# A change to a kernel

A Trainium2 kernel in raw Bass. Each change is traced through the code before it is run; then its result is given, and at the end why.

## The inputs

From the reference program:

~~~python
D_MODEL = 1024
BATCH = 1
SEQ = 2048
DEPTH = 1
CHUNK = 64
Q_BLOCK = 128
EPS = 1e-6
NEG_INF = -1e30
ATT_HEADS = 8
ATT_KV_HEADS = 2
ATT_HEAD_DIM = 64
ATT_Q_WIDTH = ATT_HEADS * ATT_HEAD_DIM
ATT_KV_WIDTH = ATT_KV_HEADS * ATT_HEAD_DIM
IDX_HEADS = 8
IDX_DIM = 32
TOPK_MAX = 256
ROPE_THETA = 500000.0
ROPE_FRACTION = 4
MLSTM_HEADS = 4
MLSTM_HEAD_DIM = 128
MLSTM_WIDTH = MLSTM_HEADS * MLSTM_HEAD_DIM
CONV_WIDTH = 4
N_GROUPS = 4
EXPERTS_PER_GROUP = 8
N_EXPERTS = N_GROUPS * EXPERTS_PER_GROUP
TOP_K_EXPERTS = 2
D_EXPERT = 512
MOE_BLOCK = 128
SPLIT_SIZES = (ATT_Q_WIDTH, ATT_KV_WIDTH, ATT_KV_WIDTH,
               IDX_HEADS * IDX_DIM, IDX_DIM, IDX_HEADS,
               MLSTM_WIDTH, MLSTM_WIDTH, MLSTM_WIDTH, MLSTM_WIDTH,
               MLSTM_HEADS, MLSTM_HEADS,
               D_MODEL, D_MODEL)
D_IN_PROJ = sum(SPLIT_SIZES)
kernel_name = 'hybrid_dsa_mlstm_hmoe_block'
~~~

The reference program's inputs, by name, type and shape:

~~~text
x: float32 [1, 2048, 1024]
positions: int32 [1, 2048]
g_norm_mix: float32 [1, 1024]
w_in: float32 [1, 1024, 5168]
g_q_att: float32 [1, 64]
g_k_att: float32 [1, 64]
w_conv_mlstm: float32 [1, 4, 1024]
b_conv_mlstm: float32 [1, 1024]
b_igate: float32 [1, 4]
b_fgate: float32 [1, 4]
g_norm_mlstm_out: float32 [1, 512]
w_proj_att: float32 [1, 512, 1024]
w_proj_mlstm: float32 [1, 512, 1024]
w_out: float32 [1, 1024, 1024]
g_norm_moe: float32 [1, 1024]
w_router_group: float32 [1, 1024, 4]
b_router_group: float32 [1, 4]
w_router_expert: float32 [1, 1024, 32]
b_router_expert: float32 [1, 32]
w_exp_gate: float32 [1, 32, 1024, 512]
w_exp_up: float32 [1, 32, 1024, 512]
w_exp_down: float32 [1, 32, 512, 1024]
~~~

## The kernel

This version passes the check below. Parts that the changes do not touch are left out, as marked.

~~~python
from contextlib import ExitStack
import concourse.bass as bass
from concourse import mybir
import numpy as np
F32 = mybir.dt.float32
F32R = mybir.dt.float32r
BF16 = mybir.dt.bfloat16
I32 = mybir.dt.int32
U32 = mybir.dt.uint32
ALU = mybir.AluOpType
ACT = mybir.ActivationFunctionType
AX = mybir.AxisListType
P = 128
SEQ, DM = 2048, 1024
NT = SEQ // P
# ... lines 16 to 20 left out
AH, AKV, AD = 8, 2, 64
# ... lines 22 to 24 left out
MH, MD = 4, 128
NG, EG, DE = 4, 8, 512
NE = NG * EG
# ... lines 28 to 35 left out
NBLK = 63
SLOTS = NBLK * P
START = 1
PRIMED = 16
USED, LAST, EMPTY = NBLK + 2, NBLK + 3, NBLK + 4
class Steps:
    def __init__(self, eng, sem):
        self.eng, self.sem, self.done, self.at, self.k = eng, sem, 0, 0, 0
    def __call__(self, ins):
        ins.then_inc(self.sem, 1)
        self.k += 1
        self.eng.wait_ge(self.sem, self.at + (self.done + self.k))
# ... lines 48 to 51 left out
        self.done, self.at, self.k = self.done + trips * per, 0, 0
class Prog:
# ... lines 54 to 57 left out
    def sw_sem(self, name, primed=False):
        s = self.nc.alloc_semaphore(name)
        if primed:
            row = self.dram(name + "_row", (P, NT), I32)
            self.nc.gpsimd.dma_start(row, self.i["positions"]).then_inc(s, PRIMED)
            self.nc.gpsimd.wait_ge(s, PRIMED)
        return s
    def semaphores(self, c, prefix="", from_start=""):
        nc, held, first = self.nc, [], from_start.split()
        def release():
            nc.clear_and_free_semaphores(held)
            nc.all_engine_barrier()
        def sem(name):
            held.append(nc.alloc_semaphore(prefix + name))
            if name in first:
                nc.gpsimd.sem_inc(held[-1], START)
            return held[-1]
        c.callback(release)
        return sem
    def dram(self, name, shape, dt=F32):
        kw = {} if self.kind == "Internal" else {"kind": self.kind}
        self.d[name] = self.nc.dram_tensor(name, shape, dt, **kw).ap()
        return self.d[name]
def hold(eng, held):
    eng.sem_inc(held, 1)
def identity(nc, pool, tile, sem):
    nc.gpsimd.memset(tile, 0.0).then_inc(sem, 1)
    pool.wait_ge(sem, 1)
    nc.gpsimd.affine_select(out=tile, in_=tile, compare_op=ALU.not_equal, fill=1.0, base=0,
                            pattern=[[-1, P]], channel_multiplier=1).then_inc(sem, 1)
def rope_freqs():
    return [float(np.float32(np.float64(ROPE_THETA) ** (-2.0 * j / 16))) for j in range(8)]
def merge_branches(pg):
# ... lines 91 to 93 left out
    with ExitStack() as c:
        sb = lambda n, s, d=F32: c.enter_context(nc.sbuf_tensor("b_" + n, s, d))
        sem = pg.semaphores(c, "b_", "wl")
# ... lines 97 to 102 left out
        y_in = [sem(f"y{k}") for k in range(4)]
        w_in = [sem(f"w{b}") for b in range(2)]
        g_in = [sem(f"g{b}") for b in range(2)]
        st = [pg.sw_sem(f"merge_stored{b}", primed=True) for b in range(2)]
        y_h, y_l, wh_ok, wl_ok, mm, sg_ok, a_ok, o_ok = (sem(n) for n in ("yh", "yl", "wh", "wl", "mm", "sg", "a", "o"))
        yr = gt[:, :, :, :].rearrange("p a b n -> p (a b n)").rearrange("p (k n) -> p k n", n=SEQ)
        FREE, FREE_MM = 2, 3
        block = c.enter_context(nc.Block())
# ... lines 111 to 119 left out
        def _(sp):
            for k in range(8):
                if k >= 2:
                    sp.wait_ge(y_l, k - 1)
                src = pg.d["y_attT" if k < 4 else "y_mlT"]
                sp.dma_start(yr[:, k % 2, :], src[:, k % 4, :]).then_inc(y_in[k % 4], 16)
            sp.wait_ge(y_l, 8)
            def weights(m, b, t):
                sp.wait_ge(wl_ok, 2 * t + START)
                for k, name in ((0, "w_proj_att"), (1, "w_proj_mlstm")):
                    sp.dma_start(raw[:, b, 4 * k:4 * k + 4, :],
                                 i[name].rearrange("(k p) (t n) -> t p k n", p=P, n=P)[bass.ds(m % KT, 1)].rearrange("o p k n -> (o p) k n")
                                 ).then_inc(w_in[b], 16)
            def gates(m, b, t):
                for s in range(2):
                    sp.wait_ge(o_ok, 2 * m + (s + 1))
                    for k in range(2):
                        sp.dma_start(gt[:, s, k, :], pg.d["projT"][bass.ds(C_GA + k * DM + m * P, P), s * HS:(s + 1) * HS]
                                     ).then_inc(g_in[s], 16)
            tiles(sp, weights, gates)
        @block.scalar
        def _(act):
            for k in range(8):
                act.wait_ge(y_in[k % 4], 16 * (k // 4 + 1))
                nc.scalar.copy(y_hi[:, k, :], yr[:, k % 2, :]).then_inc(y_h, 1)
            def weights(m, b, t):
                act.wait_ge(w_in[b], 32 * t + 32)
                act.wait_ge(mm, 4 * t + (2 * b + 1))
                nc.scalar.copy(w_hi[:, b, :, :], raw[:, b, :, :]).then_inc(wh_ok, 1)
            def gates(m, b, t):
                for s in range(2):
                    act.wait_ge(g_in[s], 32 * m + 32)
                    nc.scalar.activation(gt[:, s, :, :], gt[:, s, :, :], ACT.Sigmoid).then_inc(sg_ok, 1)
            tiles(act, weights, gates)
        @block.vector
        def _(dve):
            dve.sem_inc(o_ok, FREE)
            dve.sem_inc(a_ok, FREE)
            for k in range(8):
                dve.wait_ge(y_h, k + 1)
                nc.vector.tensor_tensor(y_lo[:, k, :], yr[:, k % 2, :], y_hi[:, k, :].bitcast(F32), ALU.subtract).then_inc(y_l, 1)
            def weights(m, b, t):
                dve.wait_ge(wh_ok, m + 1)
                nc.vector.tensor_tensor(w_lo[:, b, :, :], raw[:, b, :, :], w_hi[:, b, :, :].bitcast(F32), ALU.subtract).then_inc(wl_ok, 1)
            def merge(m, b, t):
                for s in range(2):
                    dve.wait_ge(sg_ok, 2 * m + s + 1)
                    dve.wait_ge(mm, 2 * m + (s + 1 + FREE_MM))
                    nc.vector.tensor_tensor(gt[:, s, :, :], ps[:, s, :, :], gt[:, s, :, :], ALU.mult).then_inc(a_ok, 1)
                    dve.wait_ge(a_ok, 2 * m + (s + 1 + FREE))
                    dve.wait_ge(st[s], 16 * m + PRIMED)
                    nc.vector.tensor_tensor(o[:, s, :], gt[:, s, 0, :], gt[:, s, 1, :], ALU.add).then_inc(o_ok, 1)
            tiles(dve, weights, merge)
        @block.tensor
        def _(pe):
            pe.sem_inc(mm, FREE_MM)
            pe.wait_ge(y_l, 8)
            with pe.Fori(0, KT // 2) as t:
                for b in range(2):
                    m = 2 * t + b
                    pe.wait_ge(wl_ok, m + 1 + START)
                    for s in range(2):
                        pe.wait_ge(a_ok, 2 * m + (s + 1))
                        for br in range(2):
                            for k in range(4 * br, 4 * br + 4):
                                for r, (w, y) in enumerate(((w_hi, y_hi), (w_hi, y_lo), (w_lo, y_hi))):
                                    for q in range(2):
                                        at = s * HS + q * 512
                                        last = nc.tensor.matmul(ps[:, s, br, q * 512:(q + 1) * 512], w[:, b, k, :], y[:, k, at:at + 512],
                                                                start=(k == 4 * br and r == 0), stop=(k == 4 * br + 3 and r == 2))
                        last.then_inc(mm, 1)
        @block.gpsimd
        def _(pool):
            with pool.Fori(0, KT) as m:
                for s in range(2):
                    pool.wait_ge(o_ok, 2 * m + (s + 1 + FREE))
                    pool.dma_start(m_d[bass.ds(m, 1), :, s * HS:(s + 1) * HS].rearrange("o p n -> (o p) n"), o[:, s, :]).then_inc(st[s], 16)
            for s in range(2):
# ... lines 198 to 204 stand in the diff
        sb = lambda n, s, d=F32: c.enter_context(nc.sbuf_tensor("o_" + n, s, d))
        sem = pg.semaphores(c, "o_", "lg_ok lg_ps ml xn_ok xt_ok")
        raw = sb("raw", [P, 2, DM])
        w_hi, w_lo = sb("w_hi", [P, KT, DM], F32R), sb("w_lo", [P, KT, DM], F32R)
        M = sb("m", [P, 2, KT, P])
        m_hi, m_lo = sb("m_hi", [P, 2, KT, P], F32R), sb("m_lo", [P, 2, KT, P], F32R)
        X, XN, XT, SQ = sb("x", [P, 2, DM]), sb("xn", [P, 2, DM]), sb("xT", [P, 2, KT, P]), sb("sq", [P, DM])
        G = sb("gain", [P, DM])
# ... lines 213 to 216 left out
        ps = c.enter_context(nc.psum_tensor("o_ps", [P, 2, DM], F32))
        pt = c.enter_context(nc.psum_tensor("o_pt", [P, KT, P], F32))
        pr = c.enter_context(nc.psum_tensor("o_pr", [P, 2, 512], F32))
        w_in = [sem(f"w{b}") for b in range(2)]
        m_in = [sem(f"m{b}") for b in range(2)]
        x_in = [sem(f"x{b}") for b in range(2)]
        st1 = [pg.sw_sem(f"x1_stored{b}", primed=True) for b in range(2)]
        held = sem("held")
        stn = [pg.sw_sem(f"xn_stored{b}") for b in range(2)]
        (consts, setup, wh, wl, mh, ml, mm, x1_ok, sq_ok, rt_ok, rs_ok, xn_ok, tr, xt_ok, lg_ps, lg_ok, lg_st) = (sem(n) for n in (
            "consts", "setup", "wh", "wl", "mh", "ml", "mm", "x1_ok", "sq_ok", "rt_ok", "rs_ok", "xn_ok", "tr", "xt_ok", "lg_ps", "lg_ok", "lg_st"))
        block = c.enter_context(nc.Block())
        @block.sync
        def _(sp):
# ... lines 231 to 234 left out
            sp.dma_start(G[:, :], i["g_norm_moe"].partition_broadcast(P)).then_inc(consts, 16)
            sp.dma_start(WR[:, :, 0:NG], i["w_router_group"].rearrange("(k p) n -> p k n", p=P)).then_inc(consts, 16)
            sp.dma_start(WR[:, :, NG:NR], i["w_router_expert"].rearrange("(k p) n -> p k n", p=P)).then_inc(consts, 16)
            with sp.Fori(0, NT // 2) as t:
                for b in range(2):
                    n = 2 * t + b
                    sp.wait_ge(ml, 2 * t + START)
                    sp.dma_start(M[:, b, :, :], pg.d["mergedT"][:, :, bass.ds(n * P, P)].rearrange("k p n -> p k n")).then_inc(m_in[b], 16)
                for b in range(2):
# ... lines 244 to 246 left out
                    sp.wait_ge(st1[b], 16 * t + PRIMED)
                    sp.dma_start(X[:, b, :], i["x"][bass.ds(n * P, P), :]).then_inc(x_in[b], 16)
# ... lines 249 to 252 left out
        def _(pool):
            identity(nc, pool, IDN[:, :], setup)
            nc.gpsimd.memset(eps[:, :], EPS).then_inc(setup, 1)
            with pool.Fori(0, NT // 2) as t:
                for b in range(2):
                    rows = bass.ds((2 * t + b) * P, P)
                    pool.wait_ge(x1_ok, 2 * t + b + 1)
                    pool.dma_start(x1_d[rows, :], X[:, b, :]).then_inc(st1[b], 16)
                    pool.wait_ge(xn_ok, 2 * t + b + 1 + START)
                    hold(pool, held)
                    pool.dma_start(xn_d[rows, :], XN[:, b, :]).then_inc(stn[b], 16)
            for b in range(2):
                pool.wait_ge(st1[b], 8 * NT + PRIMED)
                pool.wait_ge(stn[b], 8 * NT)
        @block.scalar
        def _(act):
            for k in range(KT):
                act.wait_ge(w_in[k % 2], 16 * (k // 2 + 1))
                nc.scalar.copy(w_hi[:, k, :], raw[:, k % 2, :]).then_inc(wh, 1)
            act.wait_ge(setup, 3)
            def transposed(t):
                for b in range(2):
# ... lines 275 to 277 left out
                    nc.scalar.copy(XT[:, b, :, :], pt[:, :, :]).then_inc(xt_ok, 1)
            def pair(t, router):
                for b in range(2):
# ... lines 281 to 283 left out
                    nc.scalar.copy(m_hi[:, b, :, :], M[:, b, :, :]).then_inc(mh, 1)
                if router:
                    transposed(t - 1)
                for b in range(2):
# ... lines 288 to 291 left out
                    nc.scalar.activation(SQ[:, :], X[:, b, :], ACT.Square, accum_out=ss[:, b:b + 1]).then_inc(sq_ok, 1)
                    act.wait_ge(sq_ok, n + 1)
                    nc.scalar.activation(rt[:, b:b + 1], ss[:, b:b + 1], ACT.Sqrt, bias=eps[:, :], scale=1.0 / DM).then_inc(rt_ok, 1)
# ... lines 295 to 299 left out
        def _(dve):
# ... lines 301 to 303 left out
            dve.wait_ge(consts, 48)
            def logits(t):
                for b in range(2):
                    n = 2 * t + b
                    dve.wait_ge(lg_ps, n + 1 + START)
                    nc.vector.tensor_copy(LG[:, bass.ds(n, 1), :], pr[:, b:b + 1, 0:NR]).then_inc(lg_ok, 1)
            def pair(t, router):
# ... lines 311 to 314 left out
                for b in range(2):
                    n = 2 * t + b
                    dve.wait_ge(mm, n + 1)
                    dve.wait_ge(x_in[b], 16 * t + 16)
                    nc.vector.tensor_tensor(X[:, b, :], ps[:, b, :], X[:, b, :], ALU.add).then_inc(x1_ok, 1)
# ... lines 320 to 335 left out
        def _(pe):
            pe.wait_ge(wl, KT)
            pe.wait_ge(setup, 2)
            pe.wait_ge(consts, 48)
# ... lines 340 to 365 left out
                product(t)
                router(t - 1)
            router(NT // 2 - 1)
# ... lines 369 to 377 stand in the diff
        sem = pg.semaphores(c, "r_")
        LG, BI = sb("lg", [P, NT, NR]), sb("bias", [P, 1, NR])
        gm, gs, ge = sb("gm", [P, NT, 1]), sb("gs", [P, NT, 1]), sb("ge", [P, NT, NG])
# ... lines 381 to 385 left out
        GA = sb("ga", [P, 2, NT])
        OH = sb("oh", [P, 2, NT, NE])
        OB = sb("ob", [P, NT, NE], BF16)
        lt, ones = sb("lt", [P, P], BF16), sb("ones", [P, P], BF16)
        rank, tot = sb("rank", [P, NT, NE]), sb("tot", [P, NT, NE])
# ... lines 391 to 403 stand in the diff
        sc = pg.sw_sem("tokens_scattered")
        block = c.enter_context(nc.Block())
        @block.sync
        def _(sp):
            sp.dma_start(LG[:, :, :], pg.d["router_logits"]).then_inc(loads, 16)
# ... lines 409 to 425 stand in the diff
            nc.gpsimd.iota(bki[:, :, 0], [[1, NBLK]], base=0, channel_multiplier=0).then_inc(setup, 1)
            pool.wait_ge(setup, 1)
            nc.gpsimd.affine_select(out=lt[:, :], in_=lt[:, :], compare_op=ALU.is_gt, fill=0.0, base=0,
                                    pattern=[[1, P]], channel_multiplier=-1).then_inc(setup, 1)
            pool.wait_ge(out_ok, 1)
            pool.wait_ge(zst, 16)
# ... lines 432 to 438 stand in the diff
            act.wait_ge(ex_in, 1)
            nc.scalar.activation(ge[:, :, :], ge[:, :, :], ACT.Exp).then_inc(ex_ok, 1)
            act.wait_ge(ex_in, 2)
            nc.scalar.activation(ex[:, :, :], df[:, :, :], ACT.Exp).then_inc(ex_ok, 1)
        @block.vector
        def _(dve):
# ... lines 445 to 453 left out
            def first_max(x, m, hot, pri, w):
                n = x.shape[2]
                s(v.tensor_reduce(m[:, :, 0], x, AX.X, ALU.max))
                s(v.tensor_tensor(pri, x, m.broadcast_to([P, NT, n]), ALU.is_equal))
                s(v.tensor_tensor(pri, pri, w.broadcast_to([P, NT, n]), ALU.mult))
                s(v.tensor_reduce(mt[:, :, 0], pri, AX.X, ALU.max))
# ... lines 460 to 474 left out
            s(v.tensor_tensor(GA[:, 1, :], GA[:, 0, :], ex[:, :, 0], ALU.mult))
# ... lines 476 to 481 left out
            v.tensor_copy(rank[:, :, :], ps[:, 0, :].rearrange("p (t e) -> p t e", e=NE))
            s(v.tensor_copy(tot[:, :, :], ps[:, 1, :].rearrange("p (t e) -> p t e", e=NE)))
# ... lines 484 to 487 left out
            s(v.tensor_scalar(nb[:, :], cum[:, NT, :], float(P - 1), 1.0 / P, ALU.add, ALU.mult))
            s(v.tensor_scalar(nb[:, :], nb[:, :], -0.498, MAGIC, ALU.add, ALU.add))
            s(v.tensor_scalar(nb[:, :], nb[:, :], MAGIC, None, ALU.subtract))
            s(v.tensor_tensor_scan(be[:, :], nb[:, :], nb[:, :], 0.0, ALU.add, ALU.bypass))
            s(v.tensor_tensor(bs[:, 0, :], be[:, :], nb[:, :], ALU.subtract))
            s(v.tensor_scalar(bs[:, 0, :], bs[:, 0, :], float(P), None, ALU.mult))
            s(v.tensor_tensor(rank[:, :, :], rank[:, :, :], bs[:, :, :].broadcast_to([P, NT, NE]), ALU.add))
# ... lines 495 to 497 left out
            s(v.tensor_reduce(SLf[:, :, :], T2[:, :, :, :], AX.X, ALU.add))
            s(v.tensor_scalar(BLf[:, :, :], SLf[:, :, :], 1.0 / P, -0.498, ALU.mult, ALU.add))
            s(v.tensor_scalar(BLf[:, :, :], BLf[:, :, :], MAGIC, MAGIC, ALU.add, ALU.subtract))
# ... lines 501 to 506 stand in the diff
            v.memset(ei[:, NBLK:USED], NE - 1)
# ... lines 508 to 514 stand in the diff
            pe.wait_ge(pe_in, 1)
            nc.tensor.matmul(ps[:, 0, :], lt[:, :], OB[:, :, :].rearrange("p t e -> p (t e)"), start=True, stop=True)
# ... lines 517 to 523 stand in the diff
        sb = lambda n, s, d=F32: c.enter_context(nc.sbuf_tensor("e_" + n, s, d))
# ... lines 525 to 532 stand in the diff
        Y = sb("y", [P, DM])
        BE = sb("be", [1, EMPTY + 1], I32)
        Z = sb("zeros", [P, DM])
        IDN = sb("ident", [P, P])
        psX = c.enter_context(nc.psum_tensor("e_pX", [P, KT, P], F32))
        psG = c.enter_context(nc.psum_tensor("e_pG", [P, 2, DE], F32))
        psH = c.enter_context(nc.psum_tensor("e_pH", [P, KH, P], F32))
        psY = c.enter_context(nc.psum_tensor("e_pY", [P, DM], F32))
        w_in = [sem(f"w{u}") for u in range(NU)]
        held, z_st = sem("held"), sem("zeros_stored")
        EARLY = KT - 2
# ... lines 544 to 550 stand in the diff
        def blocks_in_use(eng):
            eng.wait_ge(be_in, 16)
            return (eng.value_load(BE[0:1, USED:USED + 1], min_val=2 * NT, max_val=NBLK),
                    eng.value_load(BE[0:1, LAST:LAST + 1], min_val=2 * NT - 1, max_val=NBLK - 1))
        @block.sync
        def _(sp):
# ... lines 557 to 563 stand in the diff
                        sp.wait_ge(gl, last * KT + (u + 1))
                        hold(sp, held)
                    sp.dma_start(raw[:, u, 0:DE], wg[bass.ds(e, 1), u * P:(u + 1) * P, :].rearrange("o p n -> (o p) n"), **cond).then_inc(w_in[u], 16)
                    sp.dma_start(raw[:, u, DE:2 * DE], wu[bass.ds(e, 1), u * P:(u + 1) * P, :].rearrange("o p n -> (o p) n"), **cond).then_inc(w_in[u], 16)
            def load_down(e, cond, last=None):
                for k in range(KH):
                    if last is not None:
                        sp.wait_ge(dl, last * KH + (k + 1))
                        hold(sp, held)
                    sp.dma_start(raw[:, KT + k, :], wd[bass.ds(e, 1), k * P:(k + 1) * P, :].rearrange("o p n -> (o p) n"), **cond).then_inc(w_in[KT + k], 16)
            def expert(n):
                return sp.value_load(BE[0:1, bass.ds(n, 1)], min_val=0, max_val=NE - 1)
            e0, e1 = expert(0), expert(1)
            load_gate_up(e0, {})
            load_down(e0, {})
            load_gate_up(e1, dict(cond=e1 != e0), 0)
            with sp.Fori(1, NBLK) as n:
                with sp.If(n < used):
# ... lines 582 to 592 stand in the diff
            for k in range(KH):
                sp.wait_ge(w_in[KT + k], 16 * used)
                hold(sp, held)
        @block.gpsimd
        def _(pool):
# ... lines 598 to 615 stand in the diff
            pool.wait_ge(x_in, 16)
            gather(1, 1)
            with pool.Fori(0, NBLK // 2) as t:
                for b in range(2):
                    n = 2 * t + b + 1
                    with pool.If(n < used):
                        pool.wait_ge(x_in, 16 * n + 16)
                        pool.wait_ge(xt_ps, n)
                        indices(n + 1, b)
                        gather(n + 1, b)
                        store(n - 1)
            store(end)
            pool.wait_ge(x_in, 16 * used + 16)
            pool.wait_ge(y_st, 16 * used + PRIMED)
        @block.tensor
        def _(pe):
            used, end = blocks_in_use(pe)
            pe.wait_ge(setup, 2)
            def rows_t(n, b):
                pe.wait_ge(x_in, 16 * n + 16)
                pe.wait_ge(xl_ok, n)
                for k in range(KT):
                    last = nc.tensor.transpose(psX[:, k, :], XG[:, b, k * P:(k + 1) * P], IDN[:, :])
# ... lines 639 to 654 left out
            def down(n):
                pe.wait_ge(hl_ok, n + 1)
                pe.wait_ge(ya_ok, n + START)
                pe.wait_ge(yv_ok, n + START)
# ... lines 659 to 679 left out
        def _(act):
            used, end = blocks_in_use(act)
            def rows(n):
                act.wait_ge(xt_ps, n + 1)
                act.wait_ge(gu_ps, n * KT)
                nc.scalar.copy(x_hi[:, :, :], psX[:, :, :]).then_inc(xh_ok, 1)
            def gate_up_weights(n, lo, hi, first=False):
                for u in range(lo, hi):
# ... lines 688 to 690 left out
                    nc.scalar.copy(w_hi[:, u, :], raw[:, u, :]).then_inc(gh, 1)
# ... lines 692 to 695 left out
            def down_operands(n):
                act.wait_ge(ht_ps, n + 1)
                act.wait_ge(y_ps, n + START)
                nc.scalar.copy(h_hi[:, :, :], psH[:, :, :]).then_inc(hh_ok, 1)
                for k in range(KH):
                    act.wait_ge(w_in[KT + k], 16 * n + 16)
                    nc.scalar.copy(w_hi[:, KT + k, :], raw[:, KT + k, :]).then_inc(dh, 1)
# ... lines 703 to 709 stand in the diff
            gate_up_weights(1, 0, EARLY)
            gate(0)
            rows(1)
            gate_up_weights(1, EARLY, KT)
            with act.Fori(1, NBLK) as n:
                with act.If(n < used):
# ... lines 716 to 724 left out
        def _(dve):
            used, end = blocks_in_use(dve)
# ... lines 727 to 740 left out
                for k in range(KH):
                    dve.wait_ge(dh, n * KH + (k + 1))
                    nc.vector.tensor_tensor(w_lo[:, KT + k, :], raw[:, KT + k, :], w_hi[:, KT + k, :].bitcast(F32), ALU.subtract).then_inc(dl, 1)
# ... lines 744 to 750 stand in the diff
            hidden(0)
            rows(1)
            gate_up_weights(1, EARLY, KT)
            with dve.Fori(1, NBLK) as n:
                with dve.If(n < used):
                    down_operands(n - 1)
                    gate_up_weights(n + 1, 0, EARLY)
                    hidden(n)
                    rows(n + 1)
                    gate_up_weights(n + 1, EARLY, KT)
# ... lines 761 to 814 stand in the diff
    out["b_igate"] = np.repeat(out["b_igate"], NT).reshape(MH * NT, 1)
    out["b_fgate"] = np.repeat(out["b_fgate"], NT).reshape(MH * NT, 1)
    out["w_conv_mlstm"] = np.ascontiguousarray(out["w_conv_mlstm"].reshape(CONV, 2 * MH, P).transpose(2, 0, 1))
# ... lines 818 to 830 left out
def project_head(pg, h_hi, h_lo):
    nc, i = pg.nc, pg.i
    proj = pg.dram("projT", (CT * P, SEQ))
    qh_d, kh_d = pg.dram("q_parts", (2, AH * AD, SEQ)), pg.dram("k_parts", (2, AKV * AD, SEQ))
    iqh_d, ikh_d = pg.dram("iq_parts", (2, IH * ID, SEQ)), pg.dram("ik_parts", (2, ID, SEQ))
    v_d = pg.dram("v", (P, NT, AKV, AD))
    iw_d = pg.dram("iw", (P, NT, IH))
    with ExitStack() as c:
        sem = pg.semaphores(c, from_start="p1_h p1_lo p1_rt p1_tr")
# ... lines 840 to 846 left out
        consts, ident_ok = sem("p1_consts"), sem("p1_ident")
# ... lines 848 to 851 left out
        with ExitStack() as c1:
# ... lines 853 to 863 left out
            def _(sp):
                sp.dma_start(gain[:, :], i["g_norm_mix"].partition_broadcast(P)).then_inc(consts, 16)
                with sp.Fori(0, NT // 2) as t:
                    for b in range(2):
                        sp.wait_ge(h_done, 2 * t + START)
                        sp.dma_start(x_t[:, b, :], i["x"][bass.ds((2 * t + b) * P, P), :]).then_inc(x_loaded[b], 16)
                sp.dma_start(w_raw[:, :, :], w_v[:, :, ORDER[0] * P:(ORDER[0] + 1) * P]).then_inc(w_in, 16)
            @block.gpsimd
            def _(pool):
                identity(nc, pool, ident[:, :], ident_ok)
                nc.gpsimd.memset(eps[:, :], EPS).then_inc(ident_ok, 1)
            @block.scalar
            def _(act):
                act.wait_ge(ident_ok, 3)
                with act.Fori(0, NT // 2) as t:
                    for b in range(2):
                        act.wait_ge(x_loaded[b], 16 * t + 16)
                        act.wait_ge(rt_done, 2 * t + b + START)
                        nc.scalar.activation(junk[:, :], x_t[:, b, :], ACT.Square, accum_out=ss[:, b:b + 1]).then_inc(sq_done, 1)
                        act.wait_ge(sq_done, 2 * t + b + 1)
                        act.wait_ge(h_done, 2 * t + START)
                        nc.scalar.activation(rt[:, b:b + 1], ss[:, b:b + 1], ACT.Sqrt, bias=eps[:, :], scale=1.0 / DM).then_inc(rt_done, 1)
                    for b in range(2):
                        act.wait_ge(tr_done, 2 * t + b + 1 + START)
                        nc.scalar.copy(h_hi[:, :, bass.ds((2 * t + b) * P, P)], pt[:, b, :, :]).then_inc(hi_done, 1)
            @block.vector
            def _(dve):
                own = Steps(dve, v_own)
                dve.wait_ge(consts, 16)
                with dve.Fori(0, NT // 2) as t:
                    own.body(t * 2)
                    for b in range(2):
                        dve.wait_ge(rt_done, 2 * t + b + 1 + START)
                        own(nc.vector.reciprocal(rs[:, b:b + 1], rt[:, b:b + 1]))
                        dve.wait_ge(tr_done, 2 * t + START)
                        nc.vector.scalar_tensor_tensor(out=h_t[:, b, :], in0=x_t[:, b, :], scalar=rs[:, b:b + 1],
                                                       in1=gain[:, :], op0=ALU.mult, op1=ALU.mult).then_inc(h_done, 1)
                    for b in range(2):
                        dve.wait_ge(hi_done, 2 * t + b + 1)
                        at = bass.ds((2 * t + b) * P, P)
                        nc.vector.tensor_tensor(h_lo[:, :, at], pt[:, b, :, :], h_hi[:, :, at].bitcast(F32),
                                                ALU.subtract).then_inc(lo_done, 1)
                own.end(NT // 2, 2)
            @block.tensor
            def _(pe):
                pe.wait_ge(ident_ok, 3)
                with pe.Fori(0, NT // 2) as t:
                    for b in range(2):
                        pe.wait_ge(h_done, 2 * t + b + 1 + START)
                        pe.wait_ge(lo_done, 2 * t + START)
                        for k in range(KT):
                            last = nc.tensor.transpose(pt[:, b, k, :], h_t[:, b, k * P:(k + 1) * P], ident[:, :])
                        last.then_inc(tr_done, 1)
        head_operands(pg, c, sem, h_hi, h_lo, w_v, w_raw, w_hi, w_lo, w_in, ident, eps)
def head_operands(pg, c, sem, h_hi, h_lo, w_v, w_raw, w_hi, w_lo, w_in, ident, eps):
    nc, i = pg.nc, pg.i
    sb = lambda n, s, d=F32: c.enter_context(nc.sbuf_tensor("a_" + n, s, d))
    TAB, CE = sb("tables", [P, 4, SEQ]), sb("expanded", [P, 2, 4, P])
    X, T1, T2, SQ = sb("x", [P, 3, 512]), sb("t1", [P, 2, 512]), sb("t2", [P, 512]), sb("sq", [P, 3, 512])
# ... lines 923 to 938 left out
    block = c.enter_context(nc.Block())
# ... lines 940 to 946 left out
    def _(sp):
# ... lines 948 to 974 left out
        for u in range(HUNITS + 3):
            if IDX <= u < KEY:
                sp.wait_ge(x_ok, u + 1)
                sp.dma_start(proj[8 * P:9 * P, cols(u % NCH)], X[:, u % 3, :]).then_inc(x_st[u % NCH], 16)
# ... lines 979 to 992 left out
    def _(pool):
# ... lines 994 to 1007 left out
        for u in range(ROPED):
# ... lines 1009 to 1012 left out
            nc.gpsimd.tensor_tensor(T1[:, u % 2, :], X[:, u % 3, :], TAB[:, angle_table(u), cols(u % NCH)], ALU.mult).then_inc(t1_ok, 1)
    @block.tensor
    def _(pe):
# ... lines 1016 to 1034 left out
        def prepare(u):
# ... lines 1036 to 1038 left out
            if u < ROPED:
                if u >= 2:
                    pe.wait_ge(t2_ok, u - 1)
                nc.tensor.matmul(rot[:, u % 2, :], (turn_i if u < KEY else turn_a)[:, :], X[:, u % 3, :], start=True, stop=True).then_inc(rot_ok, 1)
# ... lines 1043 to 1060 left out
    def _(act):
        def weights(m):
# ... lines 1063 to 1065 left out
            nc.scalar.copy(w_hi[:, m % 2, :, :], w_raw[:, :, :]).then_inc(wh_ok, 1)
        def take(u):
# ... lines 1068 to 1075 left out
            if KEY <= u < ROPED:
                g = 1 if u < KEY + NCH else 0
                nc.scalar.activation(X[:, u % 3, :], ps[:, u % 4, :], ACT.Identity, scale=gains[:, g:g + 1]).then_inc(x_ok, 1)
# ... lines 1079 to 1081 left out
            else:
                nc.scalar.copy(X[:, u % 3, :], ps[:, u % 4, :]).then_inc(x_ok, 1)
# ... lines 1084 to 1231 left out
def tail_and_index(pg, h_hi, h_lo):
# ... lines 1233 to 1235 left out
    with ExitStack() as c:
        sb = lambda n, s, d=F32: c.enter_context(nc.sbuf_tensor("x_" + n, s, d))
        sem = pg.semaphores(c, "x_")
# ... lines 1239 to 1242 left out
        S, R, G = sb("score", [P, 4, SEQ]), sb("relu", [P, 2, 1024]), sb("above", [P, SEQ], BF16)
# ... lines 1244 to 1265 left out
        block = c.enter_context(nc.Block())
# ... lines 1267 to 1324 left out
        def _(pe):
            pace, done = Pace(), 0
# ... lines 1327 to 1360 left out
            for quad in QUADS:
                for _, n in quad:
                    for h in range(IH):
                        for lo, hi in pieces(n):
                            pace.score(hi - lo, h)
                            done = project(done)
# ... lines 1367 to 1374 left out
                done = project(done)
# ... lines 1376 to 1561 left out
def attend_and_recur(pg):
# ... lines 1563 to 1592 left out
    with ExitStack() as c:
        sb = lambda n, s, d=F32: c.enter_context(nc.sbuf_tensor("t_" + n, s, d))
        sem = pg.semaphores(c, "t_")
# ... lines 1596 to 1603 left out
        PT, RS, Y = sb("probT", [P, 3, 512]), sb("inv_sum", [AD, AKV, 512]), sb("y", [P, 2, AH // 2, P])
# ... lines 1605 to 1616 left out
        X, MN, WI = sb("m_X", [P, 2, 4, MH, P]), sb("m_MN", [P, 2, MH, P]), sb("m_WI", [P, 2, MH, P])
# ... lines 1618 to 1621 left out
        den, rec, ss, ms, rs, nw, sc = (sb("m_" + n, [P, MH]) for n in ("den", "rec", "ss", "ms", "rs", "nw", "sc"))
# ... lines 1623 to 1628 left out
        y_st = [sem(f"y_stored{b}") for b in range(2)]
# ... lines 1630 to 1635 left out
        x_in = [sem(f"m_x_in{b}") for b in range(2)]
# ... lines 1637 to 1640 left out
        block = c.enter_context(nc.Block())
# ... lines 1642 to 1927 left out
        def _(act):
# ... lines 1929 to 1934 left out
            def side(f):
# ... lines 1936 to 1941 left out
                if j is not None:
# ... lines 1943 to 1946 left out
                    a.activation(CY[:, b, :], U[:, b, 0:512], ACT.Identity, scale=wt[:, 0, m:m + 1], bias=bt[:, m:m + 1]).then_inc(y0_ok, 1)
# ... lines 1948 to 1954 left out
                if k is not None:
                    act.wait_ge(ar_ok, k + 1)
                    a.activation(AR[:, :, :], AR[:, :, :], ACT.Exp).then_inc(e_ok, 1)
                    act.wait_ge(x_in[k % 2], 96 * (k // 2 + 1))
                    a.activation(X[:, k % 2, 3], X[:, k % 2, 3], ACT.Tanh, scale=0.5).then_inc(e_ok, 1)
                k = chunk_at(f, 4)
                if k is not None:
# ... lines 1962 to 1965 left out
                    a.copy(VO[:, :, 0:MD], B2[:, 0, :].rearrange("p (h n) -> p h n", n=P)).then_inc(vo_ok, 1)
                k = chunk_at(f, 7)
                if k is not None:
# ... lines 1969 to 1971 left out
                    a.copy(hv(N1[:, :, :]), wide).then_inc(n1_ok, 1)
# ... lines 1973 to 1977 left out
            a.activation(ge[:, :], gl[:, :], ACT.Exp, scale=-1.0).then_inc(g_ex, 1)
# ... lines 1979 to 1996 left out
        def _(dve):
# ... lines 1998 to 2014 left out
            def negated(s, seen):
                dve.wait_ge(mx_ok, seen)
                v_.tensor_reduce(nmx[:, s % RING, :], mxp[:, s % 2, :, 0:len(parts(STEPS[s][0]))], AX.X, ALU.max, negate=True).then_inc(nm_ok, 1)
            def outputs(s):
# ... lines 2019 to 2022 left out
                if n >= 2 and v == 0:
                    dve.wait_ge(y_st[n % 2], 16 * (n // 2))
# ... lines 2025 to 2029 left out
            def side(f):
# ... lines 2031 to 2067 left out
                if k is not None:
                    dve.wait_ge(x_in[k % 2], 96 * (k // 2 + 1))
# ... lines 2070 to 2088 left out
                if k is not None:
# ... lines 2090 to 2105 left out
                    v_.tensor_tensor(T1[:, :, :], N1[:, :, 0:MD], sc[:, :].unsqueeze(2).broadcast_to([P, MH, MD]), ALU.mult).then_inc(t1_ok, 1)
# ... lines 2107 to 2153 left out
def build(nc, ins, out):
    pg = Prog(nc, ins)
    pg.out = out
    with ExitStack() as c:
        h_hi = c.enter_context(nc.sbuf_tensor("h_hi", [P, KT, SEQ], F32R))
# ... lines 2159 to 2165 stand in the diff
    from concourse.bass_utils import run_bass_kernel_spmd
    nc = bacc.Bacc("TRN2", target_bir_lowering=False, num_devices=1, dynamic_dma_scratch_size=8192)
    arrays, ins = {}, {}
    for name, a in layout({n: np.asarray(v) for n, v in inputs.items()}).items():
        arrays["in_" + name] = a
        ins[name] = nc.dram_tensor("in_" + name, a.shape, mybir.dt.from_np(a.dtype), kind="ExternalInput").ap()
    out = nc.dram_tensor("out_0_dram", (SEQ, DM), F32, kind="ExternalOutput").ap()
    build(nc, ins, out)
    r = run_bass_kernel_spmd(nc, [arrays], core_ids=[0])
    return r.results[0]["out_0_dram"].reshape(1, SEQ, DM)
~~~

## The check

Each version is built for the chip and then run in the instruction-level simulator with its race detector on. The run must end, and the outputs must be finite and agree with the reference within bounds. A version can fail by a data race, a semaphore race, a deadlock, NaN or inf, wrong values, a read of memory that it has not written, or a refusal by the build. The simulator fills memory that was never written with NaN and refuses most reads of bytes that still belong to an earlier tile.

## Change 1, to the kernel above

~~~diff
--- before.py
+++ after.py
@@ -198,7 +198,7 @@
                 pool.wait_ge(st[s], 16 * KT + PRIMED)
 def output_and_router(pg):
     nc, i = pg.nc, pg.i
-    x1_d, xn_d = pg.dram("x1", (SEQ, DM)), pg.dram("xn", (SEQ, DM))
+    x1_d, xn_d = pg.dram("x1", (SEQ + P, DM)), pg.dram("xn", (SEQ + P, DM))
     lg_d = pg.dram("router_logits", (P, NT, NG + NE))
     NR = NG + NE
     with ExitStack() as c:
@@ -369,9 +369,7 @@
 def route(pg):
     nc, i = pg.nc, pg.i
     NR = NG + NE
-    tok_d = pg.dram("slot_token", (SLOTS + P, 1), I32)
-    slot_d = pg.dram("slots", (P, 2, NT), I32)
-    gate_d = pg.dram("gates", (P, 2, NT))
+    tok_d = pg.dram("slot_token", (SLOTS + P, 2), I32)
     be_d = pg.dram("block_expert", (1, EMPTY + 1), I32)
     with ExitStack() as c:
         sb = lambda n, s, d=F32: c.enter_context(nc.sbuf_tensor("r_" + n, s, d))
@@ -391,13 +389,14 @@
         cum = sb("cum", [P, NT + 1, NE])
         nb, be, bs = sb("nb", [P, NE]), sb("be", [P, NE]), sb("bs", [P, 1, NE])
         T2 = sb("t2", [P, 2, NT, NE])
-        SLf, SL = sb("slf", [P, 2, NT]), sb("sl", [P, 2, NT], I32)
+        SLf = sb("slf", [P, 2, NT])
         BLf, AT = sb("blf", [P, 2, NT]), sb("at", [P, 2, NT], I32)
         w4i, w8i, tki, bki = sb("w4i", [P, 1, NG], I32), sb("w8i", [P, 1, EG], I32), sb("tki", [P, NT], I32), sb("bki", [1, NBLK, 1], I32)
         w4, w8, bk = sb("w4", [P, 1, NG]), sb("w8", [P, 1, EG]), sb("bk", [1, NBLK, 1])
         le, ef = sb("le", [1, NBLK, NE]), sb("ef", [1, NBLK])
         ei = sb("ei", [1, EMPTY + 1], I32)
-        zi = sb("zi", [P, NBLK + 1], I32)
+        zi = sb("zi", [P, NBLK + 1, 2], I32)
+        TG = sb("tg", [P, 2, NT, 2], I32)
         ps = c.enter_context(nc.psum_tensor("r_ps", [P, 2, NT * NE], F32))
         loads, setup, setup_d, own, ex_in, ex_ok, pe_in, pe_ok, out_ok, zst, st = (sem(n) for n in (
             "loads", "setup", "setup_d", "own", "ex_in", "ex_ok", "pe_in", "pe_ok", "out_ok", "zst", "st"))
@@ -409,17 +408,16 @@
             sp.dma_start(BI[:, 0, 0:NG], i["b_router_group"].partition_broadcast(P)).then_inc(loads, 16)
             sp.dma_start(BI[:, 0, NG:NR], i["b_router_expert"].partition_broadcast(P)).then_inc(loads, 16)
             sp.wait_ge(setup, 3)
-            sp.dma_start(tok_d.rearrange("(p n) o -> p (n o)", p=P), zi[:, :]).then_inc(zst, 16)
+            sp.dma_start(tok_d.rearrange("(p n) o -> p (n o)", p=P), zi[:, :, :].rearrange("p n o -> p (n o)")).then_inc(zst, 16)
             sp.wait_ge(out_ok, 1)
-            sp.dma_start(slot_d, SL[:, :, :]).then_inc(st, 16)
-            sp.dma_start(gate_d, GA[:, :, :]).then_inc(st, 16)
             sp.dma_start(be_d, ei[:, :]).then_inc(st, 16)
-            sp.wait_ge(st, 48)
+            sp.wait_ge(st, 16)
         @block.gpsimd
         def _(pool):
             nc.gpsimd.memset(lt[:, :], 1.0).then_inc(setup, 1)
             nc.gpsimd.memset(ones[:, :], 1.0)
-            nc.gpsimd.memset(zi[:, :], 0)
+            nc.gpsimd.memset(zi[:, :, 1], 0)
+            nc.gpsimd.iota(zi[:, :, 0], [[0, NBLK + 1]], base=SEQ, channel_multiplier=1)
             nc.gpsimd.iota(w4i[:, 0, :], [[-1, NG]], base=NG, channel_multiplier=0)
             nc.gpsimd.iota(w8i[:, 0, :], [[-1, EG]], base=EG, channel_multiplier=0)
             nc.gpsimd.iota(tki[:, :], [[P, NT]], base=0, channel_multiplier=1)
@@ -432,7 +430,7 @@
             pool.wait_ge(setup, 3)
             for k in range(2):
                 for t in range(NT):
-                    pool.indirect_dma_start(tok_d, bass.IndirectOffsetOnAxis(AT[:, k, t:t + 1].bitcast(U32), 0), tki[:, t:t + 1], None).then_inc(sc, 16)
+                    pool.indirect_dma_start(tok_d, bass.IndirectOffsetOnAxis(AT[:, k, t:t + 1].bitcast(U32), 0), TG[:, k, t, :], None).then_inc(sc, 16)
             pool.wait_ge(sc, 32 * NT)
         @block.scalar
         def _(act):
@@ -501,6 +499,9 @@
             s(v.tensor_scalar(BLf[:, :, :], BLf[:, :, :], 1.0 - P * (NBLK + 1), None, ALU.mult))
             s(v.scalar_tensor_tensor(out=BLf[:, :, :], in0=SLf[:, :, :], scalar=float(NBLK + 1), in1=BLf[:, :, :], op0=ALU.mult, op1=ALU.add))
             v.tensor_copy(AT[:, :, :], BLf[:, :, :])
+            for k in range(2):
+                v.tensor_copy(TG[:, k, :, 0], tki[:, :])
+            v.tensor_copy(TG[:, :, :, 1], GA[:, :, :].bitcast(I32))
             s(v.tensor_tensor(le[:, :, :], be[0:1, :].unsqueeze(1).broadcast_to([1, NBLK, NE]), bk[:, :, :].broadcast_to([1, NBLK, NE]), ALU.is_le))
             s(v.tensor_reduce(ef[:, :], le[:, :, :], AX.X, ALU.add))
             v.tensor_scalar(ei[:, 0:NBLK], ef[:, :], float(NE - 1), None, ALU.min)
@@ -508,7 +509,8 @@
             v.tensor_copy(ei[:, USED:USED + 1], be[0:1, NE - 1:NE])
             v.tensor_scalar(ei[:, LAST:LAST + 1], be[0:1, NE - 1:NE], -1.0, None, ALU.add)
             v.tensor_scalar(ei[:, EMPTY:EMPTY + 1], be[0:1, NE - 1:NE], -1.0, float(NBLK), ALU.mult, ALU.add)
-            v.tensor_copy(SL[:, :, :], SLf[:, :, :]).then_inc(out_ok, 1)
+            s(v.memset(ef[:, 0:1], 0.0))
+            dve.sem_inc(out_ok, 1)
         @block.tensor
         def _(pe):
             pe.wait_ge(setup, 3)
@@ -517,7 +519,6 @@
             nc.tensor.matmul(ps[:, 1, :], ones[:, :], OB[:, :, :].rearrange("p t e -> p (t e)"), start=True, stop=True).then_inc(pe_ok, 1)
 def experts(pg):
     nc, i = pg.nc, pg.i
-    yb_d = pg.dram("slot_out", (SLOTS, DM))
     KH = DE // P
     NU = KT + KH
     with ExitStack() as c:
@@ -525,8 +526,8 @@
         sem = pg.semaphores(c, "e_", "y_ps ya_ok yv_ok")
         raw = sb("raw", [P, NU, 1024])
         w_hi, w_lo = sb("w_hi", [P, NU, 1024], F32R), sb("w_lo", [P, NU, 1024], F32R)
-        IX = sb("ix", [P, NBLK + 1], I32)
-        XG, ix = sb("xg", [P, 2, DM]), sb("ix_now", [P, 2], I32)
+        IX = sb("ix", [P, NBLK + 1, 2], I32)
+        XG, ix, ixo = sb("xg", [P, 2, DM]), sb("ix_now", [P, 2], I32), sb("ix_out", [P, 1], I32)
         x_hi, x_lo = sb("x_hi", [P, KT, P], F32R), sb("x_lo", [P, KT, P], F32R)
         SG, H = sb("sg", [P, DE]), sb("h", [P, DE])
         h_hi, h_lo = sb("h_hi", [P, KH, P], F32R), sb("h_lo", [P, KH, P], F32R)
@@ -544,7 +545,7 @@
         (be_in, setup, gh, gl, dh, dl, xt_ps, xh_ok, xl_ok, gu_ps, sg_ok, h_ok, ht_ps, hh_ok, hl_ok, y_ps, ya_ok, yv_ok) = (
             sem(n) for n in ("be_in", "setup", "gate_up_hi", "gate_up_lo", "down_hi", "down_lo", "xt_ps", "xh_ok", "xl_ok", "gu_ps", "sg_ok", "h_ok", "ht_ps",
                              "hh_ok", "hl_ok", "y_ps", "ya_ok", "yv_ok"))
-        ix_ok = sem("ix_ok")
+        ix_ok, ixo_ok = sem("ix_ok"), sem("ixo_ok")
         ix_in, x_in, y_st = pg.sw_sem("e_ix_in"), pg.sw_sem("e_x_in"), pg.sw_sem("e_y_st", primed=True)
         block = c.enter_context(nc.Block())
         wg, wu, wd = i["w_exp_gate"], i["w_exp_up"], i["w_exp_down"]
@@ -557,7 +558,8 @@
             sp.dma_start(BE[:, :], pg.d["block_expert"]).then_inc(be_in, 16)
             used, end = blocks_in_use(sp)
             sp.wait_ge(setup, 3)
-            sp.sem_inc(z_st, 16)
+            for name in ("xn", "x1"):
+                sp.dma_start(pg.d[name][SEQ:SEQ + P, :], Z[:, :]).then_inc(z_st, 16)
             def load_gate_up(e, cond, last=None):
                 for u in range(KT):
                     if last is not None:
@@ -582,11 +584,7 @@
                     before, this, after = expert(n - 1), expert(n), expert(n + 1)
                     load_gate_up(after, dict(cond=after != this), n)
                     load_down(this, dict(cond=this != before), n - 1)
-                with sp.If(n >= used):
-                    sp.dma_start(yb_d[bass.ds(n * P, P), :], Z[:, :]).then_inc(z_st, 16)
-            empty = sp.value_load(BE[0:1, EMPTY:EMPTY + 1], min_val=0, max_val=NBLK - 2 * NT)
-            sp.wait_ge(z_st, 16 * empty + 16)
-            hold(sp, held)
+            sp.wait_ge(z_st, 32)
             for u in range(KT):
                 sp.wait_ge(w_in[u], 32 * used + 32)
                 hold(sp, held)
@@ -598,18 +596,24 @@
             identity(nc, pool, IDN[:, :], setup)
             nc.gpsimd.memset(Z[:, :], 0.0).then_inc(setup, 1)
             used, end = blocks_in_use(pool)
-            pool.dma_start(IX[:, :], pg.d["slot_token"].rearrange("(p n) o -> p (n o)", p=P)).then_inc(ix_in, 16)
+            pool.dma_start(IX[:, :, :].rearrange("p n o -> p (n o)"), pg.d["slot_token"].rearrange("(p n) o -> p (n o)", p=P)).then_inc(ix_in, 16)
             def gather(n, b):
                 pool.indirect_dma_start(XG[:, b, :], None, pg.d["xn"], bass.IndirectOffsetOnAxis(ix[:, b:b + 1].bitcast(U32), 0)).then_inc(x_in, 16)
             def indices(n, b):
-                nc.gpsimd.tensor_copy(ix[:, b:b + 1], IX[:, bass.ds(n, 1)]).then_inc(ix_ok, 1)
+                nc.gpsimd.tensor_copy(ix[:, b:b + 1], IX[:, bass.ds(n, 1), 0]).then_inc(ix_ok, 1)
                 pool.wait_ge(ix_ok, n + 1)
                 hold(pool, held)
             def store(n):
                 pool.wait_ge(ya_ok, n + 1 + START)
                 pool.wait_ge(yv_ok, n + 1 + START)
-                pool.dma_start(yb_d[bass.ds(n * P, P), :], Y[:, :]).then_inc(y_st, 16)
+                pool.wait_ge(y_st, 16 * n + PRIMED)
+                nc.gpsimd.tensor_copy(ixo[:, :], IX[:, bass.ds(n, 1), 0]).then_inc(ixo_ok, 1)
+                pool.wait_ge(ixo_ok, n + 1)
+                hold(pool, held)
+                pool.indirect_dma_start(pg.d["x1"], bass.IndirectOffsetOnAxis(ixo[:, 0:1].bitcast(U32), 0), Y[:, :], None, compute_op=ALU.add
+                                        ).then_inc(y_st, 16)
             pool.wait_ge(ix_in, 16)
+            pool.wait_ge(z_st, 32)
             indices(0, 0)
             gather(0, 0)
             indices(1, 1)
@@ -703,7 +707,8 @@
             def result(n):
                 act.wait_ge(y_ps, n + 1 + START)
                 act.wait_ge(y_st, 16 * n + PRIMED)
-                nc.scalar.copy(Y[:, 0:512], psY[:, 0:512]).then_inc(ya_ok, 1)
+                nc.scalar.activation(Y[:, 0:512], psY[:, 0:512], ACT.Identity, scale=IX[:, bass.ds(n, 1), 1].bitcast(F32)).then_inc(ya_ok, 1)
+            act.wait_ge(ix_in, 16)
             act.wait_ge(xt_ps, 1)
             nc.scalar.copy(x_hi[:, :, :], psX[:, :, :]).then_inc(xh_ok, 1)
             gate_up_weights(0, 0, KT, first=True)
@@ -744,7 +749,8 @@
             def result(n):
                 dve.wait_ge(y_ps, n + 1 + START)
                 dve.wait_ge(y_st, 16 * n + PRIMED)
-                nc.vector.tensor_copy(Y[:, 512:], psY[:, 512:]).then_inc(yv_ok, 1)
+                nc.vector.tensor_scalar(Y[:, 512:], psY[:, 512:], IX[:, bass.ds(n, 1), 1].bitcast(F32), None, ALU.mult).then_inc(yv_ok, 1)
+            dve.wait_ge(ix_in, 16)
             rows(0)
             gate_up_weights(0, 0, KT)
             gate_up_weights(1, 0, EARLY)
@@ -761,54 +767,23 @@
                     result(n - 1)
             down_operands(end)
             result(end)
-def combine(pg):
+def finish(pg):
     nc = pg.nc
     with ExitStack() as c:
-        sb = lambda n, s, d=F32: c.enter_context(nc.sbuf_tensor("c_" + n, s, d))
-        sem = pg.semaphores(c, "c_")
-        SL, GA = sb("sl", [P, 2, NT], I32), sb("ga", [P, 2, NT])
-        X, Y = sb("x", [P, 4, DM]), sb("y", [P, 4, 2, DM])
-        consts, a_ok, o_ok = sem("consts"), sem("a"), sem("o")
-        x_in = [sem(f"x{b}") for b in range(4)]
-        y_in = [pg.sw_sem(f"y_gathered{b}") for b in range(4)]
-        st = [sem(f"st{b}") for b in range(4)]
+        sem = pg.semaphores(c, "f_")
+        done = [sem(f"done{b}") for b in range(2)]
         block = c.enter_context(nc.Block())
+        ROWS = SEQ // 8
+        def copies(eng, b):
+            for k in range(b, 8, 2):
+                eng.dma_start(pg.out[k * ROWS:(k + 1) * ROWS, :], pg.d["x1"][k * ROWS:(k + 1) * ROWS, :]).then_inc(done[b], 16)
+            eng.wait_ge(done[b], 64)
         @block.sync
         def _(sp):
-            sp.dma_start(SL[:, :, :], pg.d["slots"]).then_inc(consts, 16)
-            sp.dma_start(GA[:, :, :], pg.d["gates"]).then_inc(consts, 16)
-            for t in range(NT):
-                if t >= 4:
-                    sp.wait_ge(st[t % 4], 16 * (t // 4))
-                sp.dma_start(X[:, t % 4, :], pg.d["x1"][t * P:(t + 1) * P, :]).then_inc(x_in[t % 4], 16)
-        @block.gpsimd
-        def _(pool):
-            pool.wait_ge(consts, 32)
-            for t in range(NT):
-                if t >= 4:
-                    pool.wait_ge(o_ok, t - 3)
-                for k in range(2):
-                    pool.indirect_dma_start(Y[:, t % 4, k, :], None, pg.d["slot_out"], bass.IndirectOffsetOnAxis(SL[:, k, t:t + 1].bitcast(U32), 0)
-                                            ).then_inc(y_in[t % 4], 16)
-        @block.vector
-        def _(dve):
-            dve.wait_ge(consts, 32)
-            for t in range(NT):
-                b = t % 4
-                dve.wait_ge(x_in[b], 16 * (t // 4 + 1))
-                dve.wait_ge(y_in[b], 32 * (t // 4 + 1))
-                nc.vector.scalar_tensor_tensor(out=X[:, b, :], in0=Y[:, b, 0, :], scalar=GA[:, 0, t:t + 1], in1=X[:, b, :],
-                                               op0=ALU.mult, op1=ALU.add).then_inc(a_ok, 1)
-                dve.wait_ge(a_ok, t + 1)
-                nc.vector.scalar_tensor_tensor(out=X[:, b, :], in0=Y[:, b, 1, :], scalar=GA[:, 1, t:t + 1], in1=X[:, b, :],
-                                               op0=ALU.mult, op1=ALU.add).then_inc(o_ok, 1)
+            copies(sp, 0)
         @block.scalar
         def _(act):
-            for t in range(NT):
-                act.wait_ge(o_ok, t + 1)
-                act.dma_start(pg.out[t * P:(t + 1) * P, :], X[:, t % 4, :]).then_inc(st[t % 4], 16)
-            for b in range(4):
-                act.wait_ge(st[b], 16 * (NT // 4))
+            copies(act, 1)
 def layout(a):
     out = {n: np.ascontiguousarray(v[0]) for n, v in a.items()}
     out["positions"] = np.ascontiguousarray(out["positions"].reshape(NT, P).T)
@@ -2159,7 +2134,7 @@
         h_lo = c.enter_context(nc.sbuf_tensor("h_lo", [P, KT, SEQ], F32R))
         project_head(pg, h_hi, h_lo)
         tail_and_index(pg, h_hi, h_lo)
-    for stage in (attend_and_recur, merge_branches, output_and_router, route, experts, combine):
+    for stage in (attend_and_recur, merge_branches, output_and_router, route, experts, finish):
         stage(pg)
 def kernel(**inputs):
     import concourse.bacc as bacc
~~~

### Trace

**Step 1. The diff, hunk by hunk.**
- `x1_d`, `xn_d` grow to SEQ + P = 2176 rows.
- `tok_d` becomes (8192, 2); `slots` and `gates` go.
- `SL` goes; `zi` becomes [P, 64, 2]; `TG` [P, 2, NT, 2] I32 arrives.
- Route sync: `zi` store flattened; two stores removed; `st` wait 48 becomes 16.
- Route gpsimd: memset of `zi[:, :, 1]`, iota on `zi[:, :, 0]`.
- Scatter source becomes `TG[:, k, t, :]`.
- DVE fills `TG`, then `s(memset ef)` and `dve.sem_inc(out_ok, 1)`.
- Experts: `yb_d` goes; `IX` [P, 64, 2], `ixo`, `ixo_ok` arrive.
- SP zeroes the tails of `xn` and `x1` on `z_st`; the empty-block stores and their wait go.
- Pool: `store` becomes an indirect add into `x1`, plus a `z_st` wait.
- ACT and DVE `result` scale by the gate; each waits `ix_in`.
- `combine` becomes `finish`, eight DRAM copies.

**Step 2. Slot table layout.** `AT` = SLf·64 + blk·(1 − 8192) = (s mod 128)·64 + blk. Slot 130 (block 1, position 2) gives 129, which `"(p n) o -> p (n o)"` reads at partition 2, column 1. Columns run to 63, and each row now holds two words, so partition p takes 128 contiguous words on both sides. The scatter writes two words per index from a [P, 2] source. Shapes agree.

**Step 3. Are destination indices unique in one add?** The Trainium skill's DMA page warns that an accumulate-add with a repeated index keeps only one addend. A block holds one expert, and a token's two choices are distinct slots of distinct experts. Padding is `base=SEQ, channel_multiplier=1`, thus 2048 + p: 128 different rows, the largest 2175 < 2176. The old zero filler would have repeated row 0; this iota prevents that.

**Step 4. Order between adds.** Two blocks can name one token. For n=0, `store` waits `y_st` ≥ 16, the priming. For n=1 it waits 32, which only store 0's full increment gives; for n=30, 496. At `end` = used − 1 it waits 16·end + 16, and the last pool wait is 16·used + 16. One add is in flight at a time, so neither memory nor semaphore counts mix. `ixo` is rewritten only after that same wait, and the DMA starts after `ixo_ok` ≥ n + 1.

**Step 5. Do the tails race?** SP waits `setup` 3, which follows the identity (2) and `Z` memset (1), then issues two stores. Pool waits `z_st` ≥ 32, the full sum of both, before its first gather or add. Pool reaches `Z` before `blocks_in_use`, and SP issues the `BE` load before waiting for `setup`. No cycle. The `sp.sem_inc(z_st, 16)` removal leaves 32 as the exact total.

**Step 6. Removed waits.** The `empty` wait covered only the zero stores to `yb_d`, now absent. A `hold` after `z_st` goes; the `w_in` waits with holds follow. It guarded no printed read.

**Step 7. Route's pool inputs.** `zi` is written by two unsignalled instructions on disjoint words. SP waits `setup` 3. The counted iota on `bki` and the affine_select come later on Pool; each core handles its share in order and an instruction completes only when all eight have, so both writes are complete. `tki` precedes `bki` likewise. The DVE wait for `bki` is in left-out lines; any wait covering `bki` covers `tki`.

**Step 8. Does `out_ok` still signal completed data?** A sequencer increment alone would not. Here `s(...)` attaches `own` to the memset and waits for it, and the DVE is FIFO, so the `AT`, `TG` and `ei` writes before it are complete when `sem_inc` runs. The memset overwrites `ef[0]`, read by `v.tensor_scalar(ei[:, 0:NBLK], ef...)` without a wait. Could it overtake? At least four DVE instructions stand between, and each drains before the next starts. The skill's same-engine hazard is a read after a write; this is a write after a read on one FIFO engine. The `ei` and `TG` writes have no reader on DVE in the printed lines.

**Step 9. Gate bits through an int32 copy.** `v.tensor_copy(TG[:, :, :, 1], GA.bitcast(I32))` has integer operands, which the Vector engine page says are converted to fp32, exact only below 2^24. Suppose the rounding occurs: a gate of 0.6 has bits near 1.06e9, between 2^29 and 2^30, where fp32 spacing is 64. The error is at most 32 units of 2^-23, relative 4e-6 or a little more. That is tiny, and the pattern stays a normal float. The padding gate is integer 0, unchanged. A raw copy would be exact. Neither breaks values.

**Step 10. Scaled results.** `IX[:, bass.ds(n, 1), 1].bitcast(F32)` is [P, 1] F32 in SBUF, with step 2 irrelevant. ACT takes an SBUF pointer scale; DVE has one PSUM tensor plus a pointer scalar. Both wait `ix_in` ≥ 16 first, and `IX` is never rewritten. The scalar address comes from a register; the skill does not say that is forbidden, and no printed line shows another instance. n runs 0..62, inside 64 columns. Is the pair complete? `Y` halves still signal `ya_ok` and `yv_ok`, and rewriting waits `y_st`.

**Step 11. Padding values.** Padded rows gather zeros, so gate, up and down products are 0, times 0, added to a zero tail. The gather of block `used` also finds 2048 + p. No unwritten read.

**Step 12. Legality of the add.** Accumulate is SWDGE only; this is issued from Pool, F32 to F32, SBUF source, DRAM destination.

**Step 13. `finish`.** ROWS = 256; queue 0 copies k = 0, 2, 4, 6 and queue 1 copies 1, 3, 5, 7: 64 increments each, waited in full. Sources are rows below 2048. The stage begins after Pool's last `y_st` wait and the release barrier. No reader of `slots`, `gates` or `slot_out` remains printed.

**Step 14. Space.** Experts grow by 260 bytes per partition over about 177 KiB, and route by roughly 400 bytes. Neither is near the limit.

**Step 15. Weighing.** No fault is established. The riskiest new access is the read-modify-write of `x1` across blocks, closed by `pool.wait_ge(y_st, 16 * n + PRIMED)` together with the distinct padding rows. What remains uncertain is the register-addressed scalar pointer and the unsignalled overwrite of `ef`. The forecast is that the version passes.

Verdict before the run: it passes the check (chance of passing: 80 in 100).

### Result

The version failed with a data race.

~~~text
RaceCondition: Single-core race (core 0)
WRITE(r_ef) without proper synchronization with prior op READ(r_ef) which is DVE instruction #2815, but this WRITE is only synchronized with DVE instructions through #2814.
Prior Instruction I-19934 : DVE TensorScalarPtr wait:S[r_own]>=58 out=[dt.int32@r_ei_set:[[68, 1], [1, 63]]] in=[dt.float32@r_ef_set:[[63, 1], [1, 63]], 31] op0=AluOpType.min reverse0=False op1=AluOpType.bypass reverse1=False apply_transpose=False is_tensor_scalar_addr=False is_scalar_tensor_tensor=False is_tensor_tensor_scan=False negate_second_output=False 
Current Instruction I-19939 : DVE Memset out=[dt.float32@r_ef_set:[[63, 1], [1, 1]]] mode=Const constant=0  update:S[r_own]++1
~~~

## Trying a fix

The prior access is the DVE TensorScalarPtr, instruction #2815: it waits for `r_own` >= 58 and reads all 63 words of `ef` into `ei[:, 0:NBLK]`. It signals nothing. The current access is the added `s(v.memset(ef[:, 0:1], 0.0))`, which overwrites word 0; `s` waits only after its instruction, so the memset is ordered through #2814 alone. Queue order and four instructions between do not replace a completion wait, so step 8's dismissal fails. The memset exists only to give `dve.sem_inc(out_ok, 1)` a completed predecessor. A repair needs a completion signal behind the `AT`, `TG` and `ei` writes without touching `ef`. The last `ei` write can carry `out_ok` itself, as the removed `SL` copy did; signalling the read would keep a needless write.

~~~diff
--- before.py
+++ after.py
@@ -509,7 +509,5 @@
             v.tensor_copy(ei[:, USED:USED + 1], be[0:1, NE - 1:NE])
             v.tensor_scalar(ei[:, LAST:LAST + 1], be[0:1, NE - 1:NE], -1.0, None, ALU.add)
-            v.tensor_scalar(ei[:, EMPTY:EMPTY + 1], be[0:1, NE - 1:NE], -1.0, float(NBLK), ALU.mult, ALU.add)
-            s(v.memset(ef[:, 0:1], 0.0))
-            dve.sem_inc(out_ok, 1)
+            v.tensor_scalar(ei[:, EMPTY:EMPTY + 1], be[0:1, NE - 1:NE], -1.0, float(NBLK), ALU.mult, ALU.add).then_inc(out_ok, 1)
         @block.tensor
         def _(pe):
~~~

No write to `ef` follows its read, so the reported pair is gone. `out_ok` still reaches 1, now on completion of the last DVE instruction, the pattern the passing version used for `AT` and `ei`; `own` loses one increment together with its wait. What may still show is a fault in stages that never ran: the accumulating scatter into `x1`, the register-addressed gate scalars, or `finish`. The trace's steps 4, 5 and 13 hold for the scatter into `x1` and for `finish`, so a pass is likely. Chance of passing: 83 in 100.

The patched version passed the check.

The pass confirms that the race on `ef` is gone and that no second fault was behind it in this check; the patched version was not run on a chip. It shows nothing about queue order there. The patch cures the fault by removing the overwrite, adds no order and gives up nothing of the change. It drops one wait on DVE's own semaphore, which nothing printed after it needs.

## Why change 1 failed

The rule comes from the message: in this check a same-engine overwrite on DVE needs a wait or an explicit drain that covers the earlier reader, and queue order earns no credit.

Before the change no printed line wrote `ef` after the minimum into `ei[:, 0:NBLK]` had read it. The final copy into `SL` carried `out_ok` itself, so the unsignalled reader was harmless.

On a chip the pair is likely harmless (not run). The Trainium skill's PSUM page calls the VectorE queue strict FIFO, and its Vector engine page measures staleness only for a read after a write, removed by one intervening DVE op. Four stand here.

The trace in hindsight. Step 8 went wrong. It found the exact pair, asked "Could it overtake?", counted "at least four" instructions between, and closed with "this is a write after a read on one FIFO engine". That argues for the chip. It assumed without checking that the race detector also accepts queue order.

The printed code pointed the other way. `Steps` waits after each signalled instruction on DVE's own semaphore, and in `merge` DVE waits `a_ok` between its own two instructions, there for a read after a write. `tensor_scalar(ei[:, 0:NBLK], ...)` stands outside `s(...)`, and so do the four instructions after it, so no own wait before the memset covers it.

Step 8 also says each op "drains before the next starts"; the Vector engine page adds that a next op that is not held starts earlier, so the drain was too strong a ground.

Step 15 named the "unsignalled overwrite of `ef`" as uncertain yet forecast a pass. Of the deciding steps, 4, 5 and 13 hold, and the patched version keeps the lines that they examine.

To carry over. When a change adds a write over bytes that the same engine has read, a dummy write for a completion signal included, list the earlier readers of those bytes and check that a semaphore wait or an explicit drain before the write covers each. The wait may be on the reader's own increment or on that of a later compute instruction of the same engine, as `out_ok` on the last `ei` write covers the writes before it. Without such a wait or an explicit drain, queue order and the compute instructions between a compute read and the write do not count in this checker.
